# Zero-filling of the expert slot buffer moved from the attention stage to the SSD stage of the second layer

A Trainium2 kernel in raw Bass, reviewed for correctness before it was run.

## The reference

~~~python
import math
import jax, jax.numpy as jnp
from jax import lax
import numpy as np
D_MODEL = 1024
BATCH = 1
SEQ = 128
DEPTH = 2
DEC_BATCH = 1
DEC_SEQ = 512
PAST_LEN = 128
GRID_W = 64
D_MIX = D_MODEL
SSD_WIDTH = D_MIX // 2
SSD_HEAD_DIM = 64
SSD_HEADS = SSD_WIDTH // SSD_HEAD_DIM
SSD_GROUPS = 2
SSD_STATE = 64
SSD_CONV = 5
SSD_CHUNK = 128
SSD_XBC = SSD_WIDTH + 2 * SSD_GROUPS * SSD_STATE
MLA_WIDTH = D_MIX - SSD_WIDTH
MLA_V_DIM = 64
MLA_HEADS = MLA_WIDTH // MLA_V_DIM
MLA_NOPE_DIM = 64
MLA_ROPE_DIM = 32
MLA_Q_RANK = 384
MLA_KV_RANK = 256
ROPE_THETA = 10000.0
Q_BLOCK = 128
D_FF = 2816
N_EXPERTS = 8
TOP_K = 2
D_FF_EXPERT = 1408
N_DENSE_LAYERS = (DEPTH + 1) // 2
N_MOE_LAYERS = DEPTH // 2
N_MOD = 6
EPS = 1e-6
IN_COLS = SSD_WIDTH + SSD_XBC + 2 * SSD_HEADS + MLA_Q_RANK + MLA_KV_RANK + MLA_ROPE_DIM
kernel_name = "hybrid_ssd_mla_prefix_diffusion_step"
def rms_norm(x, g):
    xf = x.astype(jnp.float32)
    y = xf * lax.rsqrt(jnp.mean(xf * xf, axis=-1, keepdims=True) + EPS)
    return (y * g.astype(jnp.float32)).astype(x.dtype)
def centred_depthwise_conv(u, w, b):
    pad = SSD_CONV // 2
    length = u.shape[1]
    up = jnp.pad(u, ((0, 0), (pad, pad), (0, 0)))
    out = b
    for k in range(SSD_CONV):
        out = out + up[:, k:k + length] * w[k]
    return out
def ssd_chunked(x, dt, a, bm, cm, h0):
    b, length, nh, p = x.shape
    n = bm.shape[-1]
    q = SSD_CHUNK
    nc = length // q
    xc = x.reshape(b, nc, q, nh, p)
    bc = bm.reshape(b, nc, q, nh, n)
    cc = cm.reshape(b, nc, q, nh, n)
    dtc = dt.reshape(b, nc, q, nh)
    la = jnp.cumsum((dtc * a).astype(jnp.float32), axis=2)
    lower = jnp.tril(jnp.ones((q, q), dtype=bool))[:, :, None]
    seg = la[:, :, :, None, :] - la[:, :, None, :, :]
    decay = jnp.exp(jnp.where(lower, seg, -jnp.inf)).astype(x.dtype)
    scores = jnp.einsum('bcthn,bcshn->bctsh', cc, bc) * decay * dtc[:, :, None, :, :]
    y_intra = jnp.einsum('bctsh,bcshp->bcthp', scores, xc)
    to_end = jnp.exp(la[:, :, -1:, :] - la).astype(x.dtype)
    chunk_states = jnp.einsum('bcshn,bcsh,bcshp->bchpn', bc, to_end * dtc, xc)
    chunk_decay = jnp.exp(la[:, :, -1, :]).astype(x.dtype)
    def step(h, inp):
        st, dec = inp
        return h * dec[:, :, None, None] + st, h
    h_final, h_start = lax.scan(step, h0, (jnp.moveaxis(chunk_states, 1, 0), jnp.moveaxis(chunk_decay, 1, 0)))
    h_start = jnp.moveaxis(h_start, 0, 1)
    y_inter = jnp.einsum('bcthn,bchpn->bcthp', cc, h_start) * jnp.exp(la).astype(x.dtype)[..., None]
    return (y_intra + y_inter).reshape(b, length, nh, p), h_final
def axial_rope_tables(n_tokens, dtype):
    rows = n_tokens // GRID_W
    row = jnp.repeat(jnp.arange(rows, dtype=jnp.float32), GRID_W)
    col = jnp.tile(jnp.arange(GRID_W, dtype=jnp.float32), rows)
    half = MLA_ROPE_DIM // 2
    inv = ROPE_THETA ** (-jnp.arange(0, half, 2, dtype=jnp.float32) / half)
    ar = row[:, None] * inv[None, :]
    ac = col[:, None] * inv[None, :]
    ang = jnp.concatenate([ar, ar, ac, ac], axis=-1)
    return jnp.cos(ang).astype(dtype), jnp.sin(ang).astype(dtype)
def apply_axial_rope(u, cos, sin):
    r1, r2, c1, c2 = jnp.split(u, 4, axis=-1)
    rot = jnp.concatenate([-r2, r1, -c2, c1], axis=-1)
    return u * cos + rot * sin
def blocked_attention(q, k, v):
    b, lq, nh, dqk = q.shape
    scale = dqk ** -0.5
    qb = jnp.moveaxis(q.reshape(b, lq // Q_BLOCK, Q_BLOCK, nh, dqk), 1, 0)
    def one_block(qblk):
        s = jnp.einsum('bqhd,bkhd->bhqk', qblk, k).astype(jnp.float32) * scale
        pr = jax.nn.softmax(s, axis=-1).astype(v.dtype)
        return jnp.einsum('bhqk,bkhd->bqhd', pr, v)
    out = lax.map(one_block, qb)
    return jnp.moveaxis(out, 0, 1).reshape(b, lq, nh, v.shape[-1])
def token_mixers(h, w_in, conv_w, conv_b, dt_bias, a_log, d_skip, ssd_norm, q_norm, w_uq, kv_norm, w_ukv,
                 mla_norm, w_out, ctx):
    b, length, _ = h.shape
    proj = h @ w_in
    s1 = SSD_WIDTH
    s2 = s1 + SSD_XBC
    s3 = s2 + 2 * SSD_HEADS
    s4 = s3 + MLA_Q_RANK
    s5 = s4 + MLA_KV_RANK
    z, xbc, dt_raw, cq, ckv, k_rope = jnp.split(proj, [s1, s2, s3, s4, s5], axis=-1)
    xbc = jax.nn.silu(centred_depthwise_conv(xbc, conv_w, conv_b))
    xs, bm, cm = jnp.split(xbc, [SSD_WIDTH, SSD_WIDTH + SSD_GROUPS * SSD_STATE], axis=-1)
    xs = xs.reshape(b, length, SSD_HEADS, SSD_HEAD_DIM)
    rep = SSD_HEADS // SSD_GROUPS
    bm = jnp.repeat(bm.reshape(b, length, SSD_GROUPS, SSD_STATE), rep, axis=2)
    cm = jnp.repeat(cm.reshape(b, length, SSD_GROUPS, SSD_STATE), rep, axis=2)
    dt = jax.nn.softplus(dt_raw.reshape(b, length, 2, SSD_HEADS) + dt_bias)
    a = -jnp.exp(a_log.astype(jnp.float32))
    if ctx is None:
        h0 = jnp.zeros((b, 2, SSD_HEADS, SSD_HEAD_DIM, SSD_STATE), h.dtype)
    else:
        h0 = ctx[2]
    y_f, h_f = ssd_chunked(xs, dt[:, :, 0], a[0], bm, cm, h0[:, 0])
    flip = lambda u: jnp.flip(u, axis=1)
    y_b, h_b = ssd_chunked(flip(xs), flip(dt[:, :, 1]), a[1], flip(bm), flip(cm), h0[:, 1])
    y_ssd = y_f + flip(y_b) + d_skip[:, None] * xs
    y_ssd = y_ssd * jax.nn.silu(z.reshape(b, length, SSD_HEADS, SSD_HEAD_DIM))
    y_ssd = rms_norm(y_ssd.reshape(b, length, SSD_WIDTH), ssd_norm)
    q = (rms_norm(cq, q_norm) @ w_uq).reshape(b, length, MLA_HEADS, MLA_NOPE_DIM + MLA_ROPE_DIM)
    q_nope, q_rope = jnp.split(q, [MLA_NOPE_DIM], axis=-1)
    ckv_n = rms_norm(ckv, kv_norm)
    if ctx is None:
        ckv_all, kr_all = ckv_n, k_rope
    else:
        cos, sin = axial_rope_tables(length, h.dtype)
        q_rope = apply_axial_rope(q_rope, cos[:, None, :], sin[:, None, :])
        kr_lat = apply_axial_rope(k_rope, cos, sin)
        ckv_all = jnp.concatenate([ctx[0], ckv_n], axis=1)
        kr_all = jnp.concatenate([ctx[1], kr_lat], axis=1)
    n_keys = ckv_all.shape[1]
    kv = (ckv_all @ w_ukv).reshape(b, n_keys, MLA_HEADS, MLA_NOPE_DIM + MLA_V_DIM)
    k_nope, v = jnp.split(kv, [MLA_NOPE_DIM], axis=-1)
    k_full = jnp.concatenate(
        [k_nope, jnp.broadcast_to(kr_all[:, :, None, :], (b, n_keys, MLA_HEADS, MLA_ROPE_DIM))], axis=-1)
    q_full = jnp.concatenate([q_nope, q_rope], axis=-1)
    o = blocked_attention(q_full, k_full, v).reshape(b, length, MLA_WIDTH)
    o = rms_norm(o, mla_norm)
    y = jnp.concatenate([y_ssd, o], axis=-1) @ w_out
    if ctx is None:
        return y, (ckv_n, k_rope, jnp.stack([h_f, h_b], axis=1))
    return y, None
def swiglu(u, w_gate, w_up, w_down):
    return (jax.nn.silu(u @ w_gate) * (u @ w_up)) @ w_down
def moe_swiglu(u, router, w_gate, w_up, w_down):
    logits = (u @ router).astype(jnp.float32)
    top_v, top_i = lax.top_k(logits, TOP_K)
    top_w = jax.nn.softmax(top_v, axis=-1)
    combine = jnp.sum(jax.nn.one_hot(top_i, N_EXPERTS, dtype=jnp.float32) * top_w[..., None], axis=-2)
    hidden = jax.nn.silu(jnp.einsum('bld,edf->blef', u, w_gate)) * jnp.einsum('bld,edf->blef', u, w_up)
    hidden = hidden * combine.astype(u.dtype)[..., None]
    return jnp.einsum('blef,efd->bld', hidden, w_down)
def trunk_layer(x, mod, norms, mix_params, ffn, ctx):
    shift1, scale1, gate1, shift2, scale2, gate2 = jnp.split(mod, N_MOD, axis=-1)
    g_pre1, g_post1, g_pre2, g_post2 = norms
    h = rms_norm(x, g_pre1) * (1 + scale1) + shift1
    y, ctx_out = token_mixers(h, *mix_params, ctx=ctx)
    x = x + gate1 * rms_norm(y, g_post1)
    h = rms_norm(x, g_pre2) * (1 + scale2) + shift2
    x = x + gate2 * rms_norm(ffn(h), g_post2)
    return x, ctx_out
def setup_inputs(seed: int = 0) -> dict:
    key = jax.random.key(seed)
    ks = jax.random.split(key, 48)
    cnt = [0]
    def nk():
        cnt[0] += 1
        return ks[cnt[0]]
    def nrm(shape, scale=1.0):
        return jax.random.normal(nk(), shape, jnp.float32) * scale
    def gain(shape):
        return 1.0 + nrm(shape, 0.05)
    dt0 = jnp.exp(jax.random.uniform(nk(), (DEPTH, 2, SSD_HEADS), jnp.float32,
                                     minval=math.log(1e-3), maxval=math.log(1e-1)))
    dt_bias = dt0 + jnp.log(-jnp.expm1(-dt0))
    a_log = jnp.log(jax.random.uniform(nk(), (DEPTH, 2, SSD_HEADS), jnp.float32, minval=1.0, maxval=16.0))
    return {
        "x_prompt": nrm((BATCH, SEQ, D_MODEL)),
        "x_sample": nrm((DEC_BATCH, DEC_SEQ, D_MODEL)),
        "cache_ckv": nrm((DEC_BATCH, DEPTH, PAST_LEN, MLA_KV_RANK)),
        "cache_krope": nrm((DEC_BATCH, DEPTH, PAST_LEN, MLA_ROPE_DIM)),
        "state_ssm": nrm((DEC_BATCH, DEPTH, 2, SSD_HEADS, SSD_HEAD_DIM, SSD_STATE), 0.5),
        "c": nrm((DEC_BATCH, D_MODEL)),
        "c_ctx": nrm((D_MODEL,)),
        "w_mod": nrm((DEPTH, D_MODEL, N_MOD * D_MODEL), 0.5 * D_MODEL ** -0.5),
        "b_mod": nrm((DEPTH, N_MOD * D_MODEL), 0.02),
        "norm_pre_mix": gain((DEPTH, D_MODEL)),
        "norm_post_mix": gain((DEPTH, D_MODEL)),
        "norm_pre_ffn": gain((DEPTH, D_MODEL)),
        "norm_post_ffn": gain((DEPTH, D_MODEL)),
        "w_in": nrm((DEPTH, D_MODEL, IN_COLS), D_MODEL ** -0.5),
        "conv_w": nrm((DEPTH, SSD_CONV, SSD_XBC), SSD_CONV ** -0.5),
        "conv_b": nrm((DEPTH, SSD_XBC), 0.02),
        "dt_bias": dt_bias,
        "a_log": a_log,
        "d_skip": gain((DEPTH, SSD_HEADS)),
        "ssd_norm": gain((DEPTH, SSD_WIDTH)),
        "q_norm": gain((DEPTH, MLA_Q_RANK)),
        "w_uq": nrm((DEPTH, MLA_Q_RANK, MLA_HEADS * (MLA_NOPE_DIM + MLA_ROPE_DIM)), MLA_Q_RANK ** -0.5),
        "kv_norm": gain((DEPTH, MLA_KV_RANK)),
        "w_ukv": nrm((DEPTH, MLA_KV_RANK, MLA_HEADS * (MLA_NOPE_DIM + MLA_V_DIM)), MLA_KV_RANK ** -0.5),
        "mla_norm": gain((DEPTH, MLA_WIDTH)),
        "w_out": nrm((DEPTH, D_MIX, D_MODEL), D_MIX ** -0.5),
        "ffn_w_gate": nrm((N_DENSE_LAYERS, D_MODEL, D_FF), D_MODEL ** -0.5),
        "ffn_w_up": nrm((N_DENSE_LAYERS, D_MODEL, D_FF), D_MODEL ** -0.5),
        "ffn_w_down": nrm((N_DENSE_LAYERS, D_FF, D_MODEL), D_FF ** -0.5),
        "moe_router": nrm((N_MOE_LAYERS, D_MODEL, N_EXPERTS), D_MODEL ** -0.5),
        "moe_w_gate": nrm((N_MOE_LAYERS, N_EXPERTS, D_MODEL, D_FF_EXPERT), D_MODEL ** -0.5),
        "moe_w_up": nrm((N_MOE_LAYERS, N_EXPERTS, D_MODEL, D_FF_EXPERT), D_MODEL ** -0.5),
        "moe_w_down": nrm((N_MOE_LAYERS, N_EXPERTS, D_FF_EXPERT, D_MODEL), D_FF_EXPERT ** -0.5),
    }
def reference(x_prompt, x_sample, cache_ckv, cache_krope, state_ssm, c, c_ctx, w_mod, b_mod,
              norm_pre_mix, norm_post_mix, norm_pre_ffn, norm_post_ffn, w_in, conv_w, conv_b, dt_bias, a_log,
              d_skip, ssd_norm, q_norm, w_uq, kv_norm, w_ukv, mla_norm, w_out, ffn_w_gate, ffn_w_up, ffn_w_down,
              moe_router, moe_w_gate, moe_w_up, moe_w_down):
    xp = x_prompt
    xs = x_sample
    silu_c = jax.nn.silu(c)
    silu_ctx = jax.nn.silu(c_ctx)
    new_ckv, new_kr, new_ssm = [], [], []
    for i in range(DEPTH):
        norms = (norm_pre_mix[i], norm_post_mix[i], norm_pre_ffn[i], norm_post_ffn[i])
        mix_params = (w_in[i], conv_w[i], conv_b[i], dt_bias[i], a_log[i], d_skip[i], ssd_norm[i], q_norm[i],
                      w_uq[i], kv_norm[i], w_ukv[i], mla_norm[i], w_out[i])
        j = i // 2
        if i % 2 == 0:
            ffn = lambda u, j=j: swiglu(u, ffn_w_gate[j], ffn_w_up[j], ffn_w_down[j])
        else:
            ffn = lambda u, j=j: moe_swiglu(u, moe_router[j], moe_w_gate[j], moe_w_up[j], moe_w_down[j])
        mod_ctx = (silu_ctx @ w_mod[i] + b_mod[i])[None, None, :]
        xp, (ckv_i, kr_i, ssm_i) = trunk_layer(xp, mod_ctx, norms, mix_params, ffn, None)
        new_ckv.append(ckv_i)
        new_kr.append(kr_i)
        new_ssm.append(ssm_i)
        mod_lat = (silu_c @ w_mod[i] + b_mod[i])[:, None, :]
        xs, _ = trunk_layer(xs, mod_lat, norms, mix_params, ffn,
                            (cache_ckv[:, i], cache_krope[:, i], state_ssm[:, i]))
    return (xp, xs, jnp.stack(new_ckv, axis=1), jnp.stack(new_kr, axis=1), jnp.stack(new_ssm, axis=1))
_drawn_inputs = setup_inputs
def setup_inputs(seed=0):
    import zlib
    import numpy as np
    out = dict(_drawn_inputs(seed))
    spreads = {}
    factors = {'d_skip': 2.792, 'q_norm': 3.516}
    for name, (base, spread) in spreads.items():
        noise = np.random.default_rng([zlib.crc32(name.encode()), seed]).standard_normal(out[name].shape)
        drawn = base * np.exp(spread * noise) if base else spread * noise
        out[name] = __import__('jax').numpy.asarray(drawn.astype(out[name].dtype))
    for name, factor in factors.items():
        out[name] = (out[name] * factor).astype(out[name].dtype)
    return out
~~~

## The kernel before

This version passed the check below.

Parts that the change does not touch are left out, as marked.

~~~python
from contextlib import ExitStack
import concourse.bass as bass
from concourse import mybir
F32 = mybir.dt.float32
F32R = mybir.dt.float32r
U32 = mybir.dt.uint32
ALU = mybir.AluOpType
ACT = mybir.ActivationFunctionType
AX_X = mybir.AxisListType.X
P = 128
D = 1024
KD = D // P
LAT = 512
CTX = 128
T = LAT + CTX
TB = T // P
LB = LAT // P
HT = T // 2
SEQ_OF = [0] * LB + [1]
SSDW, NH, HD, NG, NS = 512, 8, 64, 2, 64
XBC = SSDW + 2 * NG * NS
XF = XBC // P
TAPS = 5
PADW = 2 + LAT + 2 + 2 + CTX + 2
QR, KVR, ROPE, NOPE, VD = 384, 256, 32, 64, 64
QD = NOPE + ROPE
PAST = 128
KEYS = PAST + T
KB = KEYS // P
C_DT = SSDW + XBC
C_CQ = C_DT + 2 * NH
C_KV = C_CQ + QR
C_KR = C_KV + KVR
IN_COLS = C_KR + ROPE
NMOD = 6
FE = 1408
FT = FE // P
NE = 8
EPS = 1e-6
SCALE = float(QD) ** -0.5
FAR = -1e30
class Signal:
    def __init__(self, nc, ctx, name):
        self.sem = ctx.enter_context(nc.semaphore(name))
# ... lines 45 to 51 left out
    def close(self):
        self.base, self.sent = self.base + self.sent, 0
def insert_dim(ap, at, n):
    dims = [list(d) for d in ap.ap]
    dims.insert(at, [0, n])
    return bass.AP(tensor=ap.tensor, offset=ap.offset, ap=dims)
class Program:
    def __init__(self, nc, io, ctx):
# ... lines 60 to 65 left out
        self.psum = ctx.enter_context(nc.psum_tensor("psum", [P, 8, 512], F32))
# ... lines 67 to 80 left out
    def sb(self, name, shape, dt=F32, ctx=None):
        return (ctx or self.ctx).enter_context(self.nc.sbuf_tensor(name, shape, dt))
# ... lines 83 to 130 left out
UNIT = 512
UNITS = NMOD * D // UNIT
QUARTERS = 4
QK = KD // QUARTERS
MM_STEPS = 2
UNIT_STEPS = MM_STEPS + 1
# ... lines 137 to 210 left out
def stage_first_modulation(p):
# ... lines 212 to 247 left out
    p.close_stage()
def stage_pre_norm(p, l, which, hT, split=None, weights=None, clear=None):
    nc = p.nc
    sq, mean, root, xn, tr, ev, far_ev, far_hi, far_lo = (p.sig(n) for n in (
# ... lines 252 to 254 left out
    with ExitStack() as own:
# ... lines 256 to 258 left out
        with nc.Block() as block:
# ... lines 260 to 312 left out
            def _(dve):
                link = chained(dve_c)
                def scaled(b):
                    dve.tensor_scalar(xs[:, b % 2], p.x[:, b], p.rstd[:, b:b + 1], None, ALU.mult).then_inc(*xn.up())
                dve.wait_ge(*sq.at(TB))
                dve.tensor_scalar(p.stat[:], p.stat[:], 1.0 / D, EPS, ALU.mult, ALU.add).then_inc(*mean.up())
# ... lines 319 to 340 left out
class InWeights:
    PIECES = [(SSDW + f * P, SSDW + (f + 2) * P) for f in range(0, XF, 2)] + \
             [(C_DT, (C_DT + IN_COLS) // 2), ((C_DT + IN_COLS) // 2, IN_COLS), (0, SSDW // 2), (SSDW // 2, SSDW)]
    WIDEST = max(hi - lo for lo, hi in PIECES)
# ... lines 345 to 373 left out
def stage_in_proj(p, l, w, h_hi, h_lo, t):
# ... lines 375 to 381 left out
    groups = [(i, 2 * i + f, half) for i in range(feature_pieces) for f in range(2) for half in range(2)] + \
             [(i, b, None) for i in pieces[feature_pieces:] for b in range(TB)]
    with ExitStack() as own:
        cw, cb = p.sb(f"conv_taps{l}", [P, XF, TAPS], ctx=own), p.sb(f"conv_bias{l}", [P, XF], ctx=own)
# ... lines 386 to 388 left out
        with nc.Block() as block:
            @block.sync
            def _(sp):
# ... lines 392 to 395 left out
                for i in pieces[2:]:
                    w.load(sp, i)
            @block.gpsimd
            def _(pool):
                pool.memset(pad[:, :, 0:2], 0.0)
# ... lines 401 to 419 left out
            def _(pe):
                for g, (i, j, half) in enumerate(groups):
# ... lines 422 to 425 left out
                    for k in range(KD):
                        for n, (mw, mh) in enumerate(((hi, h_hi), (hi, h_lo), (lo, h_hi))):
                            first, final = k == 0 and n == 0, k == KD - 1 and n == 2
                            if half is None:
                                width = w.PIECES[i][1] - w.PIECES[i][0]
                                last = pe.matmul(p.psum[:, g % 8, 0:width], mh[:, k, j * P:(j + 1) * P],
                                                 mw[:, k, :], start=first, stop=final)
                            else:
                                last = pe.matmul(p.psum[:, g % 8, 0:HT], mw[:, k, (j % 2) * P:(j % 2 + 1) * P],
                                                 mh[:, k, half * HT:(half + 1) * HT], start=first, stop=final)
                    last.then_inc(*mm.up())
            @block.vector
            def _(dve):
# ... lines 439 to 441 left out
                for g, (i, j, half) in enumerate(groups):
                    dve.wait_ge(*mm.at(g + 1))
                    if half is None:
                        lo, hi = w.PIECES[i]
                        for c0, c1, tile in homes:
# ... lines 447 to 454 left out
                    dve.tensor_copy(pad[:, j % 2, 2 + HT:2 + LAT], p.psum[:, g % 8, 0:LAT - HT])
                    dve.tensor_copy(pad[:, j % 2, 6 + LAT:6 + LAT + CTX],
                                    p.psum[:, g % 8, LAT - HT:HT]).then_inc(*ev.up())
                    dve.wait_ge(*ev.at(g + 1))
                    width = PADW - 4
                    if j >= 2:
                        dve.wait_ge(*silu_done.at(j - 1))
                    link(dve, dve.tensor_scalar(acc[:, j % 2], pad[:, j % 2, 0:width], cw[:, j, 0:1], None, ALU.mult))
                    for k in range(1, TAPS):
                        ins = dve.scalar_tensor_tensor(out=acc[:, j % 2], in0=pad[:, j % 2, k:k + width],
                                                       scalar=cw[:, j, k:k + 1], in1=acc[:, j % 2],
                                                       op0=ALU.mult, op1=ALU.add)
                        if k < TAPS - 1:
                            link(dve, ins)
                    ins.then_inc(*conv_done.up())
    for signal in p.stream_signals:
        signal.close()
    p.close_stage()
def stage_ssd(p, l, t):
    nc, io = p.nc, p.io
    small = p.sig("ssd_small")
    dve_c = p.sig("dve_chain")
    dt_pre, e_neg, ln_u, a_exp, z_silu = (p.sig(n) for n in ("dt_pre", "dt_exp", "dt_log", "a_exp", "z_silu"))
    da_ready, la_ps, la_sb, la_exps = p.sig("da_ready"), p.sig("la_ps"), p.sig("la_sb"), p.sig("la_exps")
    turned, turned_out = p.sig("xs_turned"), p.sig("xs_turned_out")
    wx_ready, cs_ps, cs_used = p.sig("wx_ready"), p.sig("cs_ps"), p.sig("cs_used")
    st_in, st_turned, st_ready = p.sig("st_in"), p.sig("st_turned"), p.sig("st_ready")
    lab_ps, seg_ready, dec_ready, cb_ps, s_ready, y_ps, y_used = (p.sig(n) for n in (
        "lab_ps", "seg_ready", "decay_ready", "cb_ps", "scores_ready", "y_ps", "y_used"))
    squares = p.sig("pn_squares")
    cb_kept, parts_ready = p.sig("cb_kept"), p.sig("silu_parts_ready")
    fin_turned, fin_out, fin_stored = p.sig("fin_turned"), p.sig("fin_out"), p.sig("fin_stored")
    with ExitStack() as own:
        def sb(name, shape):
            return p.sb(f"ssd_{name}{l}", shape, ctx=own)
        dtb, alog, dsk = sb("dtb", [P, 2 * NH]), sb("alog", [P, 2 * NH]), sb("dsk", [P, NH])
        btok = sb("btok", [P, TB, P])
        s5 = [P, TB, 2 * NH]
        v, neg, e, u, ln, dt, da, la, el, te, cd = (sb(n, s5) for n in (
            "v", "neg", "e", "u", "ln", "dt", "da", "la", "el", "te", "cd"))
        cdg = sb("cdg", [P, TB, 2, NH // 2])
        wx = sb("wx", [P, 2, 2, SSDW])
        hs = sb("hs", [P, 2, TB, 256])
        stl = sb("stl", [P, 2, 2, P])
        hfin = sb("hfin", [P, 2, 256])
        junk, junk2 = sb("junk", [P, QR]), sb("junk2", [P, KVR])
        seg = sb("seg", [P, 2, NH, P])
        cbs = sb("cbs", [P, NG, P])
        t1, t2 = sb("t1", [P, SSDW]), sb("t2", [P, SSDW])
        xbc, z, xst, y = t["xbc"], t["z"], t["xst"], t["y_ssd"]
        dtr = t["dtcq"][:, :, 0:2 * NH]
        mod = Modulation(p, modulation_units(l)[0], 7, own, f"ssd{l}", 8)
        def unit_steps(n):
            return range(UNIT_STEPS * n, UNIT_STEPS * (n + 1)) if n < len(mod.units) else ()
        with nc.Block() as block:
            @block.sync
            def _(sp):
                for tile, name in ((dtb, "dt_bias"), (alog, "a_log"), (dsk, "d_skip")):
                    row = io[name][l].rearrange("a b -> (a b)") if name != "d_skip" else io[name][l]
                    sp.dma_start(tile[:], row.partition_broadcast(P)).then_inc(*small.up(16))
                for d in range(2):
                    for g in range(2):
                        sp.dma_start(stl[:, d, :, g * NS:(g + 1) * NS], io["state_ssm"][0, l, d, 4 * g:4 * g + 4].rearrange(
                            "(j h) q n -> (h q) j n", h=2)).then_inc(*st_in.up(16))
                mod.load(sp)
                sp.wait_ge(*fin_out.at(2))
                for d in range(2):
                    for g in range(2):
                        sp.dma_start(io["new_ssm"][0, l, d, 4 * g:4 * g + 4].rearrange("(j h) q n -> (h q) j n", h=2),
                                     stl[:, d, :, g * NS:(g + 1) * NS]).then_inc(*fin_stored.up(16))
                sp.wait_ge(*fin_stored.at(64))
            @block.scalar
            def _(act):
                act.wait_ge(*small.at(48))
                act.wait_ge(*dt_pre.at(1))
                act.activation(e[:], neg[:], ACT.Exp).then_inc(*e_neg.up())
                act.activation(alog[:], alog[:], ACT.Exp).then_inc(*a_exp.up())
                act.wait_ge(*dt_pre.at(2))
                act.activation(ln[:], u[:], ACT.Ln).then_inc(*ln_u.up())
                act.wait_ge(*la_sb.at(1))
                act.activation(el[:], la[:], ACT.Exp)
                act.activation(cd[:], cd[:], ACT.Exp)
                act.activation(te[:], te[:], ACT.Exp).then_inc(*la_exps.up())
                act.activation(z[:], z[:], ACT.Silu).then_inc(*z_silu.up())
                for b in range(TB):
                    for d in range(2):
                        act.wait_ge(*seg_ready.at(2 * b + d + 1))
                        act.activation(seg[:, d], seg[:, d], ACT.Exp).then_inc(*dec_ready.up())
                    if b >= 1:
                        act.wait_ge(*squares.at(2 * b))
                    act.activation(junk[:], t["dtcq"][:, b, 2 * NH:], ACT.Square,
                                   accum_out=t["stat"][:, 0, b:b + 1]).then_inc(*squares.up())
# ... lines 547 to 626 left out
            def _(dve):
                link = chained(dve_c)
                pad_conditioning(p, link, dve, parts_ready)
                dve.wait_ge(*small.at(48))
                link(dve, dve.tensor_tensor(v[:], dtr, insert_dim(dtb[:], 1, TB), ALU.add))
                dve.scalar_tensor_tensor(out=neg[:], in0=v[:], scalar=-1.0, in1=v[:], op0=ALU.mult,
                                         op1=ALU.min).then_inc(*dt_pre.up())
                dve.wait_ge(*e_neg.at(1))
                link(dve, dve.tensor_scalar(u[:], e[:], 1.0, None, ALU.add))
                link(dve, dve.tensor_scalar(dt[:], u[:], -1.0, None, ALU.add))
                link(dve, dve.tensor_tensor(dt[:], e[:], dt[:], ALU.subtract))
                dve.scalar_tensor_tensor(out=v[:], in0=v[:], scalar=0.0, in1=dt[:], op0=ALU.max,
# ... lines 639 to 642 left out
                dve.wait_ge(*a_exp.at(1))
                dve.scalar_tensor_tensor(out=da[:], in0=dt[:], scalar=-1.0, in1=insert_dim(alog[:], 1, TB),
                                         op0=ALU.mult, op1=ALU.mult).then_inc(*da_ready.up())
                dve.wait_ge(*st_turned.at(1))
# ... lines 647 to 695 left out
                for b in range(TB):
# ... lines 697 to 710 left out
                    for h in range(NH):
                        last = dve.tensor_scalar(seg[:, 0, h], seg[:, 0, h], dt[:, b, h:h + 1], None, ALU.mult)
                    link(dve, last)
                    dve.wait_ge(*dec_ready.at(2 * b + 2))
# ... lines 715 to 720 left out
                    for g in range(NG):
                        last = dve.tensor_tensor(seg[:, 0, 4 * g:4 * g + 4], seg[:, 0, 4 * g:4 * g + 4],
                                                 insert_dim(cbs[:, g], 1, 4), ALU.mult)
                    last.then_inc(*s_ready.up())
                    for step in unit_steps(2 + b)[0:MM_STEPS]:
# ... lines 726 to 734 left out
                        return la_exp.to_broadcast([P, NG, NH // NG, HD])
                    dve.wait_ge(*y_ps.at(b + 1))
                    link(dve, dve.tensor_tensor(by_group(t1[:]), inter(0), heads_la(0), ALU.mult))
                    link(dve, dve.tensor_tensor(by_group(t2[:]), inter(1), heads_la(1), ALU.mult))
                    link(dve, dve.tensor_tensor(t1[:], t1[:], t2[:], ALU.add))
                    link(dve, dve.tensor_tensor(heads(t2[:]), heads(xst[:, b]), dsk[:].to_broadcast([P, NH, HD]),
                                                ALU.mult))
                    link(dve, dve.tensor_tensor(t2[:], p.psum[:, 4], t2[:], ALU.add))
                    link(dve, dve.tensor_tensor(t1[:], t1[:], t2[:], ALU.add))
                    if b == 0:
                        dve.wait_ge(*z_silu.at(1))
                    dve.tensor_tensor(y[:, b], t1[:], z[:, b], ALU.mult).then_inc(*y_used.up())
                    for step in unit_steps(2 + b)[MM_STEPS:]:
                        mod.on_vector(dve, step)
                dve.wait_ge(*fin_turned.at(1))
                dve.tensor_copy(stl[:, 0], p.psum[:, 4, 0:256].rearrange("p (j c) -> p j c", j=2)).then_inc(*fin_out.up())
                dve.tensor_copy(stl[:, 1], p.psum[:, 4, 256:512].rearrange("p (j c) -> p j c", j=2)).then_inc(*fin_out.up())
    p.close_stage()
def stage_attention(p, l, t, slots=None):
    nc, io = p.nc, p.io
    w_in, gains_in, cache_in = p.sig("at_w_in"), p.sig("at_gains_in"), p.sig("at_cache_in")
    mean, root, rs = p.sig("at_mean"), p.sig("at_root"), p.sig("at_rstd")
    kvn, krt_ready, lat_tr, lat_ev = p.sig("at_kvn"), p.sig("at_krt"), p.sig("at_lat_turned"), p.sig("at_lat_out")
    new_out = p.sig("at_new_stored")
    gm_ps, gm_ev, qt_ready = p.sig("at_gemm_ps"), p.sig("at_gemm_out"), p.sig("at_q_ready")
    tr_ps, tr_ev = p.sig("at_turned"), p.sig("at_turned_out")
    sc_ps, mx_ready, e_ready, pt_ps, pt_ev, o_ps, o_ev = (p.sig(n) for n in (
        "at_scores_ps", "at_max", "at_exp", "at_probs_turned", "at_probs_out", "at_o_ps", "at_o_out"))
    zeroed = p.sig("at_zeroed")
    dve_c = p.sig("dve_chain")
    QF, VF = QR // P, KVR // P
    with ExitStack() as own:
        def sb(name, shape):
            return p.sb(f"at_{name}{l}", shape, ctx=own)
        wq = sb("wq", [P, QF, NH * QD])
        wkv = sb("wkv", [P, VF, NH * (NOPE + VD)])
        gq, kvrow = sb("gq", [P, QF]), sb("kvrow", [P, KVR])
        cos, sin = sb("cos", [P, LB, ROPE]), sb("sin", [P, LB, ROPE])
        past = sb("past", [P, KVR])
        krt = sb("krt", [P, KB, QD])
        stat, rstd = t["stat"], sb("rstd", [P, 2, TB])
        cqT = sb("cqT", [P, QF, T])
        ckvT = sb("ckvT", [P, VF, KEYS])
        qtok = sb("qtok", [P, 2, NH * QD])
        ra, rb = sb("ra", [P, NH, ROPE]), sb("rb", [P, NH, ROPE])
        qT = sb("qT", [P, NH, T])
        kT = t["qkv_room"].rearrange("p (h k) -> p h k", h=NH)
        vt = sb("vt", [P, KB, NH * VD])
        prob = sb("prob", [P, 2, LAT + PAST])
        probT = sb("probT", [P, 2, LAT + PAST])
        mx = sb("mx", [P, 2 * NH, 2])
        total = sb("total", [P, 2, NH])
        zeros = sb("zeros", [P, D]) if slots else None
        cq, ckr, o = t["dtcq"][:, :, 2 * NH:], t["ckr"], t["o"]
        ck, kr = ckr[:, :, 0:KVR], ckr[:, :, KVR:KVR + ROPE]
        mod = Modulation(p, modulation_units(l)[1], 7, own, f"at{l}", 6)
        turns = [("past", 0)] + [("tok", b) for b in range(TB)]
        items = [(b, h) for b in range(TB) for h in range(NH)]
        step_at = {s * 5 // 2: s for s in range(len(mod.steps))}
        def keys_of(b):
            return (0, PAST + LAT) if b < LB else (PAST + LAT, KEYS)
        with nc.Block() as block:
            @block.sync
            def _(sp):
                with nc.allow_non_contiguous_dma(reason="one gain per partition"):
                    sp.dma_start(gq[:], io["q_norm"][l].rearrange("(k p) -> p k", p=P)).then_inc(*gains_in.up(16))
                sp.dma_start(kvrow[:], io["kv_norm"][l].partition_broadcast(P)).then_inc(*gains_in.up(16))
                sp.dma_start(cos[:], io["rope_cos"].rearrange("(b p) r -> p b r", p=P)).then_inc(*gains_in.up(16))
                sp.dma_start(sin[:], io["rope_sin"].rearrange("(b p) r -> p b r", p=P)).then_inc(*gains_in.up(16))
                sp.dma_start(past[:], io["cache_ckv"][0, l]).then_inc(*cache_in.up(16))
                sp.wait_ge(*zeroed.at(1))
                sp.dma_start(krt[:, 0, NOPE:QD], io["cache_krope"][0, l]).then_inc(*cache_in.up(16))
                sp.dma_start(wq[:], io["w_uq"][l].rearrange("(k p) f -> p k f", p=P)).then_inc(*w_in.up(16))
                sp.dma_start(wkv[:], io["w_ukv"][l].rearrange("(k p) f -> p k f", p=P)).then_inc(*w_in.up(16))
                sp.dma_start(io["new_krope"][0, l], kr[:, LB]).then_inc(*new_out.up(16))
                sp.wait_ge(*kvn.at(TB))
                sp.dma_start(io["new_ckv"][0, l], ck[:, LB]).then_inc(*new_out.up(16))
                mod.load(sp)
                if slots:
                    sp.wait_ge(*zeroed.at(2))
                    for i in range(1, MAX_BLOCKS + 2):
                        sp.dma_start(slots["slots"][i * SL:(i + 1) * SL], zeros[:]).then_inc(slots["cleared"], 16)
                sp.wait_ge(*new_out.at(32))
            @block.gpsimd
            def _(pool):
                pool.memset(krt[:], 0.0).then_inc(*zeroed.up())
                if slots:
                    pool.memset(zeros[:], 0.0).then_inc(*zeroed.up())
            @block.scalar
            def _(act):
                act.wait_ge(*mean.at(1))
                act.activation(rstd[:], stat[:], ACT.Sqrt).then_inc(*root.up())
                for n, (b, h) in enumerate(items):
                    lo, hi = keys_of(b)
                    act.wait_ge(*mx_ready.at(n + 1))
                    if n >= 2:
                        act.wait_ge(*pt_ps.at(n - 1))
                    if b >= 2 and h == 0:
                        act.wait_ge(*o_ev.at(b - 1))
                    w = (hi - lo) // 2
                    act.activation(prob[:, n % 2, 0:hi - lo].rearrange("p (a k) -> p a k", a=2),
                                   p.psum[:, 2 * (n % 2):2 * (n % 2) + 2, 0:w], ACT.Exp,
                                   bias=mx[:, n % (2 * NH), 1:2], scale=SCALE,
                                   accum_out=total[:, b % 2, h:h + 1]).then_inc(*e_ready.up())
            @block.tensor
            def _(pe):
# ... lines 841 to 849 left out
                for n, (kind, b) in enumerate(turns):
# ... lines 851 to 854 left out
                    for k in range(VF):
                        src = past[:, k * P:(k + 1) * P] if kind == "past" else ck[:, b, k * P:(k + 1) * P]
                        last = pe.transpose(p.psum[:, 2 * (n % 4), k * P:(k + 1) * P], src, p.ident[:])
                    if kind == "tok":
# ... lines 859 to 876 left out
                for h in range(NH):
                    if h < 2:
                        pe.wait_ge(*gm_ev.at(TB - 1 + h))
                    else:
                        pe.wait_ge(*gm_ev.at(TB + h - 1))
                    for part in range(2):
# ... lines 883 to 945 left out
            def _(dve):
                link = chained(dve_c)
                def rotate(u, b, n):
                    def quarters(ap):
                        return ap.rearrange("p n (a s r) -> p (n a) s r", a=2, s=2) if n == 1 else \
                            ap.rearrange("p n (a s r) -> p n a s r", a=2, s=2)
                    c, s = insert_dim(cos[:, b], 1, n), insert_dim(sin[:, b], 1, n)
                    link(dve, dve.tensor_tensor(ra[:, 0:n], u, c, ALU.mult))
                    for side in range(2):
# ... lines 955 to 966 left out
                for b in range(TB):
                    dve.scalar_tensor_tensor(out=ck[:, b], in0=ck[:, b], scalar=rstd[:, 1, b:b + 1], in1=kvrow[:],
                                             op0=ALU.mult, op1=ALU.mult)
                    dve.tensor_scalar(cq[:, b], cq[:, b], rstd[:, 0, b:b + 1], None, ALU.mult).then_inc(*kvn.up())
                dve.wait_ge(*zeroed.at(1))
                for b in range(LB):
                    link(dve, dve.tensor_copy(krt[:, 1 + b, NOPE:QD], kr[:, b]))
# ... lines 974 to 1018 left out
                def largest(n):
# ... lines 1020 to 1024 left out
                    link(dve, dve.tensor_reduce(m[:, 0:1], p.psum[:, 2 * (n % 2):2 * (n % 2) + 2, 0:w],
                                                mybir.AxisListType.XY, ALU.max))
                    dve.tensor_scalar(m[:, 1:2], m[:, 0:1], -SCALE, None, ALU.mult).then_inc(*mx_ready.up())
                def take_block(b):
                    dve.wait_ge(*o_ps.at(NH * (b + 1)))
# ... lines 1030 to 1204 left out
SL = P
MAX_BLOCKS = (2 * T - NE) // SL + NE
SLOT_ROWS = (MAX_BLOCKS + 2) * SL
def stage_router(p, l, hT, r):
# ... lines 1209 to 1216 left out
    with ExitStack() as own:
# ... lines 1218 to 1233 left out
        with nc.Block() as block:
# ... lines 1235 to 1241 left out
            def _(pool):
# ... lines 1243 to 1248 left out
                pool.wait_ge(*turned_dve.at(TB))
                pool.wait_ge(r["cleared"], 16 * (MAX_BLOCKS + 1))
                for j in range(2):
                    for b in range(TB):
                        pool.indirect_dma_start(
                            out=r["slots"], out_offset=bass.IndirectOffsetOnAxis(ap=r["slot"][:, j, b:b + 1], axis=0),
                            in_=ht[:, b], in_offset=None).then_inc(r["dispatched"], 16)
            @block.tensor
            def _(pe):
# ... lines 1258 to 1333 left out
G_PIECES = 2 * FT
PIECES = G_PIECES + KD
SLOT = [i % 4 for i in range(G_PIECES)] + [2, 3, 0, 1, 2, 3, 2, 3]
PAIR = [i % 4 for i in range(G_PIECES)] + [2, 3, 0, 1, 2, 3, 2, 3]
# ... lines 1338 to 1341 left out
GW = 256
GROUPS = [(c, min(c + GW, FE), D // (2 * (min(c + GW, FE) - c))) for c in range(0, FE, GW)]
NGR = len(GROUPS)
GROUP_PIECES = [(g, j) for g, (_, _, deep) in enumerate(GROUPS) for j in range(KD // deep)]
GROUP_LAST = [max(i for i, (of, _) in enumerate(GROUP_PIECES) if of == g) for g in range(NGR)]
GU = len(GROUP_PIECES)
EXPERT_PIECES = GU + FT
RING = 5
WHOLE_F = 3
SPLIT_F = FT - WHOLE_F
SPLIT = GU + SPLIT_F
SPLIT_GROUPS = SPLIT_F * P // GW
LANDINGS = [(0, 1), (1, 2), (2, 4), (4, 8), (8, 12), (12, 16), (16, 20), (20, 22), (22, 26), (26, SPLIT), (SPLIT, EXPERT_PIECES)]
LANDING_OF = [n for n, (lo, hi) in enumerate(LANDINGS) for _ in range(lo, hi)]
def stage_sparse_experts(p, l, r):
    nc, io = p.nc, p.io
    sem = p.sig
    N, WG = EXPERT_PIECES, NGR - SPLIT_GROUPS
# ... lines 1360 to 1367 left out
    with ExitStack() as own:
# ... lines 1369 to 1390 left out
        with nc.Block() as block:
            @block.sync
            def _(sp):
                sp.wait_ge(r["dispatched"], 16 * 2 * TB)
                sp.wait_ge(*zeroed.at(len(credit) + 1))
                n = n_blocks(sp)
                with sp.Fori(0, MAX_BLOCKS) as b:
                    with sp.If(b < n):
                        e = sp.value_load(r["table"][0:1, bass.ds(b, 1)], min_val=0, max_val=NE - 1)
                        fresh = sp.value_load(r["table"][0:1, bass.ds(b + MAX_BLOCKS, 1)], min_val=0, max_val=1)
                        sp.wait_ge(*x_turned.at(b + 1))
                        sp.dma_start(xg[:], slot_rows((b + 1) * SL)).then_inc(*x_in.up(16))
                        for i in range(N):
                            if i < SPLIT:
# ... lines 1405 to 1408 left out
                sp.wait_ge(*x_turned.at(n + 1))
                sp.dma_start(xg[:], slot_rows((n + 1) * SL)).then_inc(*x_in.up(16))
            @block.scalar
            def _(act):
# ... lines 1413 to 1416 left out
                def take_outputs():
                    for half in range(2):
                        act.activation(ysb[:, half * 512:(half + 1) * 512], p.psum[:, half], ACT.Copy).then_inc(*y_out.up(1))
                act.wait_ge(*zeroed.at(len(credit) + 1))
                act.dma_start(r["slots"][0:SL], ysb[:]).then_inc(*y_stored.up(16))
                n = n_blocks(act)
                act.wait_ge(*x_turned.at(2))
                take_tokens()
                with act.Fori(0, MAX_BLOCKS) as b:
                    with act.If(b < n):
# ... lines 1427 to 1440 left out
                        for i in range(SPLIT):
                            lo, hi = LANDINGS[LANDING_OF[i]]
                            act.wait_ge(*raw_in[LANDING_OF[i]].at(16 * (hi - lo) * (b + 1)))
                            act.wait_ge(*piece_done.at(b * N + (SPLIT + i - RING + 1 if i < RING else N + i - RING + 1)))
                            act.activation(wh[:, i % RING], raw_of(i), ACT.Copy).then_inc(*hi_done.up(1))
                            if i == RING - 1:
# ... lines 1447 to 1449 left out
                                act.wait_ge(*y_out.at(2 * (b + 1)))
                                act.dma_start(slot_rows(b * SL), ysb[:]).then_inc(*y_stored.up(16))
                            if i >= 7 and (i - 7) % 4 == 0 and (i - 7) // 4 < NGR - 1:
                                gate((i - 7) // 4)
# ... lines 1454 to 1464 left out
                act.wait_ge(*y_out.at(2 * (n + 1)))
                act.dma_start(slot_rows(n * SL), ysb[:]).then_inc(r["y_last"], 16)
            @block.tensor
            def _(pe):
# ... lines 1469 to 1473 left out
                n = n_blocks(pe)
                pe.wait_ge(*zeroed.at(len(credit) + 1))
                pe.wait_ge(*x_in.at(16))
                turn_tokens()
# ... lines 1478 to 1532 left out
            def _(dve):
# ... lines 1534 to 1540 left out
                for j, (signal, count) in enumerate(credit.items()):
                    dve.memset(spare[:, j:j + 1], 0.0).then_inc(*signal.up(count))
                dve.memset(ysb[:], 0.0).then_inc(*zeroed.up(1))
                dve.engine_nop().then_inc(*zeroed.up(len(credit)))
                n = n_blocks(dve)
                take_tokens(0)
# ... lines 1547 to 1636 left out
def stage_dense(p, l, hi, lo, acc):
    nc, io = p.nc, p.io
    halves_ff = 2
    sem = lambda name: p.ctx.enter_context(nc.semaphore(f"{name}{l}"))
# ... lines 1641 to 1644 left out
    with ExitStack() as own:
# ... lines 1646 to 1659 left out
        with nc.Block() as block:
# ... lines 1661 to 1668 left out
            def _(act):
                with act.Fori(0, halves_ff) as e:
                    for i in range(PIECES):
# ... lines 1672 to 1675 left out
                        if i % 2 == 1 and 0 <= f < FT:
                            act.wait_ge(piece_done, (e + 1) * PIECES + 2 * f + 1)
                            act.wait_ge(taken, (e + 1) * PIECES + 2 * f)
                            act.activation(sg[:].rearrange("p (a c) -> p a c", a=2),
                                           p.psum[:, 2 * PAIR[2 * f]:2 * PAIR[2 * f] + 2, 0:HT],
                                           ACT.Silu).then_inc(gate_act, 1)
            @block.gpsimd
            def _(pool):
                with pool.Fori(0, halves_ff) as e:
# ... lines 1685 to 1690 left out
            def _(pe):
                pe.wait_ge(zeroed, 1)
                with pe.Fori(0, halves_ff) as e:
                    for i in range(PIECES):
                        pe.wait_ge(lo_done, (e + 1) * PIECES + i + 1)
                        pe.wait_ge(taken, (e + 1) * PIECES + last_user(PAIR, i) + 1)
                        if i == G_PIECES:
                            pe.wait_ge(hid_ready, (e + 1) * FT)
                        steps = KD if i < G_PIECES else FT
                        mh, ml = (hi, lo) if i < G_PIECES else (hh, hl)
                        for k in range(steps):
                            cols = slice(k * P, (k + 1) * P)
# ... lines 1703 to 1709 left out
            def _(dve):
                dve.memset(sg[:, 0:1], 0.0).then_inc(lo_done, PIECES)
                dve.memset(sg[:, 1:2], 0.0).then_inc(piece_done, PIECES)
                dve.memset(sg[:, 2:3], 0.0).then_inc(taken, PIECES)
                dve.engine_nop().then_inc(zeroed, 1)
                with dve.Fori(0, halves_ff) as e:
                    links = 0
# ... lines 1717 to 1721 left out
                    for i in range(PIECES):
# ... lines 1723 to 1726 left out
                        if i < G_PIECES:
# ... lines 1728 to 1735 left out
                            dve.engine_nop().then_inc(taken, 2)
                        else:
                            m = acc[:, i - G_PIECES].rearrange("p (a c) -> p a c", a=2)
                            dve.tensor_tensor(m, m, halves, ALU.add).then_inc(taken, 1)
    p.close_stage()
def stage_ffn_out(p, l, acc, token_major):
# ... lines 1742 to 1745 left out
    with ExitStack() as own:
# ... lines 1747 to 1754 left out
        with nc.Block() as block:
# ... lines 1756 to 1767 left out
            def _(pe):
                gate_rows(p, pe, l, 1, gr_ps, gr_ev)
                for b in range(0 if token_major else TB):
                    if b >= 2:
                        pe.wait_ge(*res.at(b - 1))
# ... lines 1773 to 1785 left out
def build(nc, io):
    with ExitStack() as ctx:
        p = Program(nc, io, ctx)
        slot_dram = nc.dram_tensor("slots", (SLOT_ROWS, D), F32, kind="Internal").ap()
        slots = {"slots": slot_dram}
        for name in ("cleared", "dispatched", "y_last"):
            slots[name] = ctx.enter_context(nc.semaphore(f"slots_{name}"))
        stage_setup(p)
        stage_first_modulation(p)
        for l in range(2):
            with ExitStack() as mixer:
                def sb(name, shape, where=mixer):
                    return p.sb(f"mx_{name}{l}", shape, ctx=where)
                t = {"z": sb("z", [P, TB, SSDW]), "dtcq": sb("dtcq", [P, TB, 2 * NH + QR]),
                     "ckr": sb("ckr", [P, TB, KVR + ROPE]),
                     "xst": sb("xst", [P, TB, SSDW]), "stat": sb("stat", [P, 2, TB]), "qkv_room": sb("qkv_room", [P, NH * KEYS])}
                t["y_ssd"] = t["z"]
                t["o"] = t["xst"]
                p.silu_wide = p.sb(f"silu_wide{l}", [P, KD, 32], ctx=mixer)
                scan = mixer.enter_context(ExitStack())
                t["xbc"] = sb("xbc", [P, XF, T], scan)
                with ExitStack() as inner:
                    hi = p.sb(f"hm_hi{l}", [P, KD, T], F32R, ctx=inner)
                    lo = p.sb(f"hm_lo{l}", [P, KD, T], F32R, ctx=inner)
                    weights = InWeights(p, l, t["qkv_room"], inner)
                    stage_pre_norm(p, l, 0, None, (hi, lo), weights)
                    stage_in_proj(p, l, weights, hi, lo, t)
                stage_ssd(p, l, t)
                scan.close()
                stage_attention(p, l, t, slots if l == 1 else None)
                stage_out_proj(p, l, t)
            if l == 1:
                for prefix in ("at_", "win_", "conv_", "ssd_"):
                    p.retire(prefix)
            with ExitStack() as ffn:
                if l % 2 == 0:
                    acc = p.sb(f"acc{l}", [P, KD, T], ctx=ffn)
                    with ExitStack() as inner:
                        hi = p.sb(f"h_hi{l}", [P, KD, T], F32R, ctx=inner)
                        lo = p.sb(f"h_lo{l}", [P, KD, T], F32R, ctx=inner)
                        stage_pre_norm(p, l, 1, None, (hi, lo), clear=acc[:])
                        stage_dense(p, l, hi, lo, acc)
                    stage_ffn_out(p, l, acc, token_major=False)
                else:
                    r = {"kept_x": nc.dram_tensor("kept_x", (T, D), F32, kind="Internal").ap(),
                         "slot": p.sb("slot", [P, 2, TB], U32, ctx=ffn),
                         "share": p.sb("share", [P, 2, TB], ctx=ffn),
                         "table": p.sb("table", [1, 2 * MAX_BLOCKS + 2], I32, ctx=ffn),
                         **slots}
                    with ExitStack() as norm:
                        hT = p.sb(f"hTf{l}", [P, KD, T], ctx=norm)
# ... lines 1837 to 1841 left out
def rope_tables():
# ... lines 1843 to 1845 left out
    col = np.tile(np.arange(64, dtype=np.float32), rows)
    half = ROPE // 2
    inv = (np.float32(10000.0) ** (-np.arange(0, half, 2, dtype=np.float32) / half)).astype(np.float32)
    ar, ac = row[:, None] * inv[None, :], col[:, None] * inv[None, :]
    ang = np.concatenate([ar, ar, ac, ac], axis=-1).astype(np.float32)
    sign = np.repeat(np.array([-1, 1, -1, 1], np.float32), half // 2)
# ... lines 1852 to 1861 left out
_OUTS = {"y_prompt": (1, CTX, D), "y_sample": (1, LAT, D), "new_ckv": (1, 2, CTX, KVR),
         "new_krope": (1, 2, CTX, ROPE), "new_ssm": (1, 2, 2, NH, HD, NS)}
def kernel(**inputs):
# ... lines 1865 to 1872 left out
    for name, a in arrays.items():
        io[name] = nc.dram_tensor(name, a.shape, mybir.dt.from_np(a.dtype), kind="ExternalInput").ap()
    for name, shape in _OUTS.items():
        io[name] = nc.dram_tensor(f"out_{name}", shape, F32, kind="ExternalOutput").ap()
# ... lines 1877 to 1880 left out
~~~

## The change

The DRAM buffer `slots` must hold zeros before the router scatters tokens into it. The change issues those 18 block clears earlier, in layer 1's SSD stage on the ScalarE DMA queue, so that they overlap the scan and leave attention's SyncE queue free for weights. A quarter-width tile of zeros, cleared by GpSimd and repeated four times by a zero-step source dimension, replaces the full-width tile. The router's wait on `cleared` still gates the scatter.

~~~diff
--- before.py
+++ after.py
@@ -469,9 +469,9 @@
                     ins.then_inc(*conv_done.up())
     for signal in p.stream_signals:
         signal.close()
     p.close_stage()
-def stage_ssd(p, l, t):
+def stage_ssd(p, l, t, slots=None):
     nc, io = p.nc, p.io
     small = p.sig("ssd_small")
     dve_c = p.sig("dve_chain")
     dt_pre, e_neg, ln_u, a_exp, z_silu = (p.sig(n) for n in ("dt_pre", "dt_exp", "dt_log", "a_exp", "z_silu"))
@@ -503,8 +503,9 @@
         t1, t2 = sb("t1", [P, SSDW]), sb("t2", [P, SSDW])
         xbc, z, xst, y = t["xbc"], t["z"], t["xst"], t["y_ssd"]
         dtr = t["dtcq"][:, :, 0:2 * NH]
         mod = Modulation(p, modulation_units(l)[0], 7, own, f"ssd{l}", 8)
+        zeros, zeros_ready = sb("zeros", [P, D // 4]), p.sig("ssd_zeros")
         def unit_steps(n):
             return range(UNIT_STEPS * n, UNIT_STEPS * (n + 1)) if n < len(mod.units) else ()
         with nc.Block() as block:
             @block.sync
@@ -522,10 +523,19 @@
                     for g in range(2):
                         sp.dma_start(io["new_ssm"][0, l, d, 4 * g:4 * g + 4].rearrange("(j h) q n -> (h q) j n", h=2),
                                      stl[:, d, :, g * NS:(g + 1) * NS]).then_inc(*fin_stored.up(16))
                 sp.wait_ge(*fin_stored.at(64))
+            if slots:
+                @block.gpsimd
+                def _(pool):
+                    pool.memset(zeros[:], 0.0).then_inc(*zeros_ready.up())
             @block.scalar
             def _(act):
+                if slots:
+                    act.wait_ge(*zeros_ready.at(1))
+                    for i in range(1, MAX_BLOCKS + 2):
+                        act.dma_start(slots["slots"][i * SL:(i + 1) * SL].rearrange("p (q c) -> p q c", q=4),
+                                      insert_dim(zeros[:], 1, 4)).then_inc(slots["cleared"], 16)
                 act.wait_ge(*small.at(48))
                 act.wait_ge(*dt_pre.at(1))
                 act.activation(e[:], neg[:], ACT.Exp).then_inc(*e_neg.up())
                 act.activation(alog[:], alog[:], ACT.Exp).then_inc(*a_exp.up())
@@ -749,9 +759,9 @@
                 dve.wait_ge(*fin_turned.at(1))
                 dve.tensor_copy(stl[:, 0], p.psum[:, 4, 0:256].rearrange("p (j c) -> p j c", j=2)).then_inc(*fin_out.up())
                 dve.tensor_copy(stl[:, 1], p.psum[:, 4, 256:512].rearrange("p (j c) -> p j c", j=2)).then_inc(*fin_out.up())
     p.close_stage()
-def stage_attention(p, l, t, slots=None):
+def stage_attention(p, l, t):
     nc, io = p.nc, p.io
     w_in, gains_in, cache_in = p.sig("at_w_in"), p.sig("at_gains_in"), p.sig("at_cache_in")
     mean, root, rs = p.sig("at_mean"), p.sig("at_root"), p.sig("at_rstd")
     kvn, krt_ready, lat_tr, lat_ev = p.sig("at_kvn"), p.sig("at_krt"), p.sig("at_lat_turned"), p.sig("at_lat_out")
@@ -783,9 +793,8 @@
         prob = sb("prob", [P, 2, LAT + PAST])
         probT = sb("probT", [P, 2, LAT + PAST])
         mx = sb("mx", [P, 2 * NH, 2])
         total = sb("total", [P, 2, NH])
-        zeros = sb("zeros", [P, D]) if slots else None
         cq, ckr, o = t["dtcq"][:, :, 2 * NH:], t["ckr"], t["o"]
         ck, kr = ckr[:, :, 0:KVR], ckr[:, :, KVR:KVR + ROPE]
         mod = Modulation(p, modulation_units(l)[1], 7, own, f"at{l}", 6)
         turns = [("past", 0)] + [("tok", b) for b in range(TB)]
@@ -809,18 +818,12 @@
                 sp.dma_start(io["new_krope"][0, l], kr[:, LB]).then_inc(*new_out.up(16))
                 sp.wait_ge(*kvn.at(TB))
                 sp.dma_start(io["new_ckv"][0, l], ck[:, LB]).then_inc(*new_out.up(16))
                 mod.load(sp)
-                if slots:
-                    sp.wait_ge(*zeroed.at(2))
-                    for i in range(1, MAX_BLOCKS + 2):
-                        sp.dma_start(slots["slots"][i * SL:(i + 1) * SL], zeros[:]).then_inc(slots["cleared"], 16)
                 sp.wait_ge(*new_out.at(32))
             @block.gpsimd
             def _(pool):
                 pool.memset(krt[:], 0.0).then_inc(*zeroed.up())
-                if slots:
-                    pool.memset(zeros[:], 0.0).then_inc(*zeroed.up())
             @block.scalar
             def _(act):
                 act.wait_ge(*mean.at(1))
                 act.activation(rstd[:], stat[:], ACT.Sqrt).then_inc(*root.up())
@@ -1809,11 +1812,11 @@
                     lo = p.sb(f"hm_lo{l}", [P, KD, T], F32R, ctx=inner)
                     weights = InWeights(p, l, t["qkv_room"], inner)
                     stage_pre_norm(p, l, 0, None, (hi, lo), weights)
                     stage_in_proj(p, l, weights, hi, lo, t)
-                stage_ssd(p, l, t)
+                stage_ssd(p, l, t, slots if l == 1 else None)
                 scan.close()
-                stage_attention(p, l, t, slots if l == 1 else None)
+                stage_attention(p, l, t)
                 stage_out_proj(p, l, t)
             if l == 1:
                 for prefix in ("at_", "win_", "conv_", "ssd_"):
                     p.retire(prefix)
~~~

## The check

The check is the build for the chip, then a run in the instruction-level simulator with its race detector on. The run must end, and the outputs must be finite and agree with the reference within bounds. The ways it can end:

A. it passes
B. a data race: two accesses to the same memory (SBUF, PSUM or DRAM) that nothing orders, a PSUM bank conflict among them
C. a semaphore race: a wait that different increments can meet, or an increment or clear that is not ordered with a wait and can change what the wait sees
D. deadlock or hang: instructions wait on each other for ever, whether the build finds the cycle, the simulator stops, or the run times out
E. NaN or inf turns up in an output or on the way
F. wrong values: finite, but they differ from the reference by more than the check allows
G. a read of memory that was never written or still holds another tile's data, or an access out of bounds
H. the build refuses the kernel: no space, an operand or instruction that the hardware rules do not allow, or a check of the builder such as low-precision accumulation
I. the chip stops the program with an error

## The review, before the run

**Counts on `cleared`.** `range(1, MAX_BLOCKS + 2)` with `MAX_BLOCKS = 1272 // 128 + 8 = 17` gives 18 DMAs and 288 increments. The router waits for `16 * (MAX_BLOCKS + 1)`, which is 288. Only layer 1 passes `slots`, so nothing is counted twice. Safe.

**DRAM `slots`.** The clears write blocks 1 to 18. The indirect scatter follows `pool.wait_ge(r["cleared"], ...)`, and block 0 is written later from `ysb`. Safe.

**Fill before read.** The GpSimd memset increments `zeros_ready`, and ScalarE waits with `act.wait_ge(*zeros_ready.at(1))` before it issues any DMA. GpSimd waits for nothing, so there is no cycle. In layer 0 the signal is neither raised nor awaited. Safe.

**Attention's `zeroed`.** With the second memset gone, only `zeroed.at(1)` remains, and the `krt` memset meets it. Safe.

**Shapes.** The source pattern is `[[256,128],[0,4],[1,256]]`. The destination is a 128×1024 block viewed as `p q c`, which is `[128,4,256]`. A source may repeat, and each run is 1 KiB. Safe.

**Space.** From the visible shapes, SSD needs about 15,360 B for `xbc`, 44,800 B for its own tiles, a modulation ring, and 1,024 B for `zeros`. Reading the last argument of `Modulation` as ring depth, with 4 KiB per `[P, QK, 512]` slot, the ring is 32 KiB. The total is about 94 KB above the mixer tiles. Attention took about 117 KB there before the change, so this fits. One more semaphore is a small risk.

**Lifetime of `zeros`: the least trusted place.** The tile belongs to `own` and is freed when `stage_ssd` returns. The clears read it asynchronously, and their only completion signal is `slots["cleared"]`. Nothing in SSD waits for that. SyncE ends on `fin_stored.at(64)`, which covers the `new_ssm` stores only. ScalarE's instructions after the clears depend on other signals. An engine barrier at the block's end orders the issue of a ScalarE DMA, not its completion. The Trainium skill's page "DMA: Bandwidth & Descriptors" says the full completion count is the ordering an author has.

The first visible wait on `cleared` is in the router, after all of attention and the out projection. The question is therefore whether attention reuses those bytes.

Measured from the end of the mixer tiles, and counting only the visible tiles and the ring, `zeros` lies at about 15,360 + 44,800 + 32,768 = 92,928 and ends near 93,952. `scan.close()` then frees `xbc`, so attention allocates from offset 0. Its tiles from `wq` through `total` sum to about 88,052 B. Its own modulation ring follows, with slot 1 at about 92,148 to 96,244. `mod.load(sp)` fills that ring by DMA from the SyncE queue. With a smaller ring slot the bytes would fall under `prob` or `vt` instead. Attention's footprint is larger than SSD's, so some attention tile covers them.

That leaves a ScalarE-queue DMA reading `zeros` and an attention write to the same SBUF bytes, with no semaphore path between them. By time the clears (9.4 MB, a few tens of microseconds) probably finish during the scan, so values would likely be right. A detector that works from ordering would still report the pair.

The old version also left its clears unawaited when attention freed its tile. That tile sat at about 88,052 to 92,148. A smaller out projection could leave those bytes untouched until the router's wait. The old pass therefore does not vouch for the new location, where the next stage is the larger one. What remains uncertain is the hidden `close_stage` and the exact allocator layout.

**Numerics.** Nothing in the arithmetic changes. The new GpSimd block is safe if the omitted SSD lines define none.

Chances: A 0.23, B 0.66, C 0.03, D 0.01, E 0.01, F 0.01, G 0.02, H 0.03, I 0.00.

Forecast: B.

## The result

The version failed with a data race.

~~~text
RaceCondition: Single-core race (core 0)
WRITE(wmod_at1) without proper synchronization with prior op READ(ssd_zeros1) that updates slots_cleared to 288, but this WRITE only waited on slots_cleared >= 0. Both are SDMA packets (numbered per (queue, engine) ring, over the whole run, in the order their producers registered them): prior is packets on HWDGE queue of Activation (qActDynamicHW) engines 0,1,2,3,4,5,6,7,8,9,10,11,12,13,14,15 (#29 on engine 0); current is packets on HWDGE queue of SP (qSPDynamicHW) engines 0,1,2,3,4,5,6,7,8,9,10,11,12,13,14,15 (#229 on engine 0): different DMA queues, and nothing but a waited semaphore orders  [cut]
Prior Instruction I-9120 : ACT DMACopy out=[dt.float32@slots_set+2359296:[[256, 512], [1, 1], [1, 256]]] in=[dt.float32@ssd_zeros1_set:[[256, 128], [0, 4], [1, 256]]] queue=qActDynamicHW mode=Copy oob_is_err=True cce_op=AluOpType.bypass single_packet=False ant_dge_precooked=False  update:S[slots_cleared]+=16
Current Instruction I-10024 :  SP DMACopy out=[dt.float32@wmod_at1_set+1024:[[6144, 128], [512, 2], [1, 512]]] in=[dt.float32@w_mod_set+7869952:[[6144, 128], [786432, 2], [1, 512]]] queue=qSPDynamicHW mode=Copy oob_is_err=True cce_op=AluOpType.bypass single_packet=False ant_dge_precooked=True  update:S[weights_landed1]+=16
~~~

## The repair

A later version passed the same check. Against the failing version:

~~~diff
--- before.py
+++ after.py
@@ -518,18 +518,20 @@
                         sp.dma_start(stl[:, d, :, g * NS:(g + 1) * NS], io["state_ssm"][0, l, d, 4 * g:4 * g + 4].rearrange(
                             "(j h) q n -> (h q) j n", h=2)).then_inc(*st_in.up(16))
                 mod.load(sp)
                 sp.wait_ge(*fin_out.at(2))
                 for d in range(2):
                     for g in range(2):
                         sp.dma_start(io["new_ssm"][0, l, d, 4 * g:4 * g + 4].rearrange("(j h) q n -> (h q) j n", h=2),
                                      stl[:, d, :, g * NS:(g + 1) * NS]).then_inc(*fin_stored.up(16))
                 sp.wait_ge(*fin_stored.at(64))
+                if slots:
+                    sp.wait_ge(slots["cleared"], 16 * (MAX_BLOCKS + 1))
             if slots:
                 @block.gpsimd
                 def _(pool):
                     pool.memset(zeros[:], 0.0).then_inc(*zeros_ready.up())
             @block.scalar
             def _(act):
                 if slots:
                     act.wait_ge(*zeros_ready.at(1))
                     for i in range(1, MAX_BLOCKS + 2):
~~~

## Why

**The fault.** In `stage_ssd`, the tile `zeros` is created with `sb("zeros", [P, D // 4])`, so it lives in `own` and its bytes are freed when the stage returns. ScalarE starts 18 DMAs that read it: `for i in range(1, MAX_BLOCKS + 2)` with `MAX_BLOCKS` = 17. Their only completion signal is `slots["cleared"]`. No instruction shown in the SSD stage waits on it. SyncE's last wait, `sp.wait_ge(*fin_stored.at(64))`, covers the `new_ssm` stores alone. The first visible wait on `cleared` is in the router, after attention and the out projection.

**The pair in the message.** The prior instruction writes `slots` at offset 2359296. That is 18 · 128 · 1024, so it is the last clear, i = 18, and it brings the semaphore to 18 · 16 = 288. Its source is `ssd_zeros1` with the pattern `[[256, 128], [0, 4], [1, 256]]`. The current instruction is a SyncE DMA into `wmod_at1`, attention's modulation ring. It had "only waited on slots_cleared >= 0", which means that nothing ordered before this write had waited for that semaphore to rise.

**Why the bytes coincide.** The message shows a ring row of 6144 elements: six slots of 1024 elements, or 4096 B each. The write goes to offset 1024, which is slot 1. Counting the visible tiles from the end of the mixer tiles gives these positions:
- SSD: `xbc` 15,360 + the stage's own tiles 44,800 + a ring of 8 · 4096 = 92,928. On this count the 1,024 B of `zeros` end at 93,952.
- Attention, after `scan.close()`: the tiles from `wq` to `total` take 88,052 B. Ring slot 1 then spans 92,148 to 96,244.

Slot 1 contains all of `zeros`. The layout is counted without the omitted lines, but the tool names the same tile and slot.

**Order of events.** ScalarE issues the clears near the start of its SSD work. SyncE finishes the SSD stage and reaches `mod.load(sp)` in attention, whose DMA writes the ring slot. Nothing ties that write to the completion of the last clear's read.

**The repair.** The curing line is `sp.wait_ge(slots["cleared"], 16 * (MAX_BLOCKS + 1))` at the end of SyncE's SSD program. It waits for 288, the full count of all 18 clears. SyncE issues the ring load later in its own order, so every read of `zeros` has ended before the reported write starts. This is a real cure and not a silencing: it supplies the missing completion wait before the stage's tiles are given up. It stands after the `new_ssm` stores, so the clears can still overlap the scan. The guard `if slots:` leaves the wait out in layer 0, where `slots` is `None` and no clear is issued. The repair contains no other lines.

**What is not settled.** The message names only the last clear; the other 17 had no wait either. How other engines are ordered after SyncE's wait depends on the block end; the later pass shows that it is enough for the check.

The earlier version also freed its zeros in attention without a wait there, yet it passed. At least two explanations remain. Nothing may have reused its bytes before the router's wait. Or its clears, issued from SyncE, may have shared a DMA queue with the next writer; the message gives "different DMA queues" as part of its reason. No run separates them.

## On a chip

It could do harm: the Trainium skill's page "DMA: Bandwidth & Descriptors" says that only the full completion count orders dependent DMAs, so a late clear could copy modulation weights into `slots` in place of zeros. The clears start early in the stage and move about 9.4 MB, so they would probably be done by then; no chip run is shown. Whether stray values in unused slot rows would reach an output depends on omitted code.

## The review in hindsight

The review was right, and in detail. The deciding step was to ask what ends the lifetime of `zeros`: "Nothing in SSD waits for that." It then laid out both stages' tiles and placed the buffer under "slot 1 at about 92,148 to 96,244", written by `mod.load(sp)`. The tool named that ring, that slot and that engine. The guess that the last argument of `Modulation` is a ring depth with 4 KiB slots is confirmed by the 6144-element row in the message.

One gap remains. In explaining why the old version passed, it considered only the position of the tile ("That tile sat at about 88,052 to 92,148"). The change also moved the clears from SyncE's queue to ScalarE's, and the message counts the difference of queues among its reasons. The review did not weigh that.

## What to carry to other kernels

When a ScalarE-queue or SyncE-queue DMA is moved into an earlier stage, treat its source tile as in use until its completion is known through a wait, and find that wait before an engine or a DMA on another queue writes the tile's freed bytes. A wait further on may protect the destination and still leave the source open to the next stage's tiles. Lay out the following stage's tiles over the freed bytes with numbers. A pass of the old placement says little, because the tile's position and the issuing queue have both changed.
